# A change to a kernel

A Trainium2 kernel in Tile. Each change is traced through the code before it is run; then its result is given, and at the end why.

## The inputs

From the reference program:

~~~python
D_MODEL = 1024
BATCH = 1
SEQ = 1024
DEPTH = 1
MEM_LEN = 256
RMS_EPS = 1e-6
SB_HEADS = 16
SB_HEAD_DIM = 64
SB_WIDTH = SB_HEADS * SB_HEAD_DIM
SB_BLOCK = 128
SSM_EXPAND = 2
SSM_INNER = SSM_EXPAND * D_MODEL
SSM_HEAD_DIM = 64
SSM_HEADS = SSM_INNER // SSM_HEAD_DIM
SSM_GROUPS = 4
SSM_STATE = 128
SSM_CONV = 4
SSM_CHUNK = 128
SSM_CONV_DIM = SSM_INNER + 2 * SSM_GROUPS * SSM_STATE
XA_HEADS = 4
XA_HEAD_DIM = D_MODEL // XA_HEADS
FFN_HIDDEN = ((8 * D_MODEL + 767) // 768) * 256
IN_SIZES = (SB_WIDTH, SB_WIDTH, SB_WIDTH, SSM_INNER, SSM_CONV_DIM, SSM_HEADS, D_MODEL, D_MODEL)
IN_WIDTH = 3 * SB_WIDTH + SSM_INNER + SSM_CONV_DIM + SSM_HEADS + 2 * D_MODEL
kernel_name = "hybrid_stickbreak_ssd_gated_block"
_drawn_inputs = setup_inputs
def setup_inputs(seed: int = 0) -> dict:
    key = jax.random.key(seed)
    ks = jax.random.split(key, 32)
    f32 = jnp.float32
    def dense(k, shape, fan_in):
        return jax.random.normal(k, shape, f32) * (fan_in ** -0.5)
    def gain(k, shape):
        return 1.0 + 0.02 * jax.random.normal(k, shape, f32)
    dt0 = jnp.exp(jax.random.uniform(ks[5], (DEPTH, SSM_HEADS), f32,
                                     minval=math.log(1e-3), maxval=math.log(1e-1)))
    dt_bias = dt0 + jnp.log(-jnp.expm1(-dt0))
    a_log = jnp.log(jax.random.uniform(ks[6], (DEPTH, SSM_HEADS), f32, minval=1.0, maxval=16.0))
    return {
        "x": jax.random.normal(ks[0], (BATCH, SEQ, D_MODEL), f32),
        "mem": jax.random.normal(ks[1], (BATCH, MEM_LEN, D_MODEL), f32),
        "g_pre_mix": gain(ks[2], (DEPTH, D_MODEL)),
        "w_in": dense(ks[3], (DEPTH, D_MODEL, IN_WIDTH), D_MODEL),
        "conv_w": dense(ks[4], (DEPTH, SSM_CONV, SSM_CONV_DIM), SSM_CONV),
        "conv_b": 0.01 * jax.random.normal(ks[7], (DEPTH, SSM_CONV_DIM), f32),
        "dt_bias": dt_bias,
        "a_log": a_log,
        "d_skip": 1.0 + 0.1 * jax.random.normal(ks[8], (DEPTH, SSM_HEADS), f32),
        "g_ssm_norm": gain(ks[9], (DEPTH, SSM_INNER)),
        "w_br_att": dense(ks[10], (DEPTH, SB_WIDTH, D_MODEL), SB_WIDTH),
        "w_br_ssm": dense(ks[11], (DEPTH, SSM_INNER, D_MODEL), SSM_INNER),
        "w_mix_out": dense(ks[12], (DEPTH, D_MODEL, D_MODEL), D_MODEL),
        "g_post_mix": gain(ks[13], (DEPTH, D_MODEL)),
        "g_pre_xa": gain(ks[14], (DEPTH, D_MODEL)),
        "g_mem": gain(ks[15], (DEPTH, D_MODEL)),
        "w_xq": dense(ks[16], (DEPTH, D_MODEL, D_MODEL), D_MODEL),
        "w_xkv": dense(ks[17], (DEPTH, D_MODEL, 2 * D_MODEL), D_MODEL),
        "w_xo": dense(ks[18], (DEPTH, D_MODEL, D_MODEL), D_MODEL),
        "g_post_xa": gain(ks[19], (DEPTH, D_MODEL)),
        "g_pre_ffn": gain(ks[20], (DEPTH, D_MODEL)),
        "w_gu": dense(ks[21], (DEPTH, D_MODEL, 2 * FFN_HIDDEN), D_MODEL),
        "w_down": dense(ks[22], (DEPTH, FFN_HIDDEN, D_MODEL), FFN_HIDDEN),
        "g_post_ffn": gain(ks[23], (DEPTH, D_MODEL)),
    }
def setup_inputs(seed=0):
    import zlib
    import numpy as np
    out = dict(_drawn_inputs(seed))
    spreads = {}
    factors = {'conv_b': 6.044,
     'g_ssm_norm': 4.316,
     'g_post_mix': 3.446,
     'g_pre_xa': 4.465,
     'g_mem': 3.002,
     'g_post_xa': 12.957,
     'g_pre_ffn': 11.753,
     'g_post_ffn': 23.603}
    for name, (base, spread) in spreads.items():
        noise = np.random.default_rng([zlib.crc32(name.encode()), seed]).standard_normal(out[name].shape)
        drawn = base * np.exp(spread * noise) if base else spread * noise
        out[name] = __import__('jax').numpy.asarray(drawn.astype(out[name].dtype))
    for name, factor in factors.items():
        out[name] = (out[name] * factor).astype(out[name].dtype)
    return out
~~~

## The kernel

This version passes the check below. Parts that the changes do not touch are left out, as marked.

~~~python
from contextlib import ExitStack
import concourse.bass as bass
import concourse.tile as tile
from concourse import mybir
from concourse.masks import make_identity
from concourse._compat import with_exitstack
F32 = mybir.dt.float32
F32R = mybir.dt.float32r
BF16 = mybir.dt.bfloat16
AF = mybir.ActivationFunctionType
ALU = mybir.AluOpType
PSUM = bass.MemoryType.PSUM
DRAM = bass.MemoryType.DRAM
P = 128
S = 1024
D = 1024
KT = D // P
NCH = S // P
HALF = 512
EPS = 1e-6
C_Q, C_K, C_V, C_Z = 0, 1024, 2048, 3072
C_X, C_DT, C_GA = 5120, 8192, 8224
NH, HD = 16, 64
NG, GH = 4, 8
FFN = 2816
NF = FFN // P
ML = 256
FILL_LEFT, FILL_RIGHT = 96, 224
BIG, FAR = 3.0e38, -(2.0 ** 120)
@with_exitstack
def hybrid_block(ctx, tc, a, out, dbg=None):
    nc = tc.nc
    V, A, G, T = nc.vector, nc.scalar, nc.gpsimd, nc.tensor
    def pool(stack, name, bufs=1, space=None, side=None):
        kw = {} if space is None else {"space": space}
        if side is not None:
            kw["side"] = side
        if space is not DRAM:
            kw["reuse_waits"] = "tile"
        return stack.enter_context(tc.tile_pool(name=name, bufs=bufs, **kw))
    uid = [0]
    def mk(pl, shape, dt, tag, bufs=None):
        uid[0] += 1
        kw = {} if bufs is None else {"bufs": bufs}
        return pl.tile(shape, dt, tag=tag, name=f"{tag}_{uid[0]}", **kw)
    dram = pool(ctx, "scratch", 1, DRAM)
    def scr(name, shape, dt=F32):
        return dram.tile(shape, dt, tag=name, name=name)
    x_in, w_in = a["x"][0], a["w_in"][0]
    xs_d = [scr(f"xs_d{g}", [S, HALF]) for g in range(NG)]
    zs_d = scr("zs_d", [S, 2048])
    bf_d = scr("bf_d", [NG, P, S])
# ... lines 53 to 58 stand in the diff
    key_d = scr("key_d", [2, 32, S])
    end_d = scr("end_d", [1, NCH, 32])
    dt_d = scr("dt_d", [32, S])
    hb_d = [scr(f"hb_d{i}", [P, 4, HALF]) for i in range(2)]
    kT_d = scr("kT_d", [P, KT, ML])
    vx_d = scr("vx_d", [ML, D])
    gu_d = scr("gu_d", [FFN, S])
    x2_d = scr("x2_d", [S, D])
    x3_d = scr("x3_d", [S, D])
    u_d = scr("u_d", [4, P, HALF])
    dts_d = scr("dts_d", [2, P, S // 4])
    turn = [0]
    def hi_sb(o, i, eng=None):
        if eng is None:
            turn[0] += 1
            eng = "pa"[turn[0] % 2]
        if eng == "p":
            G.tensor_scalar(o, i, 1.0, 0.0, ALU.mult, ALU.add)
        elif eng == "v":
            V.tensor_copy(o, i)
        else:
            A.activation(o, i, AF.Copy)
    def lo_of(o, i, hi, eng=V):
        eng.tensor_tensor(o, i, hi.bitcast(F32), ALU.subtract)
    def mm3(ps, sh, sl, mh, ml, start, stop):
        first = T.matmul(ps, sh, mh, start=start, stop=False)
        T.matmul(ps, sh, ml, start=False, stop=False)
        T.matmul(ps, sl, mh, start=False, stop=stop)
        return first
    def load_split(wp, src, shape, rb=3, eng=None):
        raw = mk(wp, shape, F32, "wraw", bufs=rb)
        nc.sync.dma_start(raw, src)
        hi = mk(wp, shape, F32R, "whi")
        lo = mk(wp, shape, F32R, "wlo")
        hi_sb(hi, raw, eng)
        lo_of(lo, raw, hi)
        return hi, lo
    def colblock(w, c0, n=P):
        return w[:, c0:c0 + n].rearrange("(k p) f -> p k f", p=P)
    cp = pool(ctx, "const")
    ident = mk(cp, [P, P], F32, "ident")
    make_identity(nc, ident)
    rows = {"conv_b": 0, "g_ssm_norm": 24}
    prmT = mk(cp, [P, 256], F32, "prmT")
    def columns(pp, tag, sp, stag):
        both = mk(sp, [P, 4, P], F32, stag)
        prm = [both[:, i] for i in range(2)]
        G.memset(both[:, 0:2], 0.0)
        nc.sync.dma_start(prm[0][0:96, :], a["conv_w"][0].rearrange("t (f p) -> (t f) p", p=P))
        for nm, n in (("conv_b", 24), ("g_ssm_norm", 16)):
            nc.sync.dma_start(prm[1][rows[nm]:rows[nm] + n, :], a[nm][0].rearrange("(f p) -> f p", p=P))
        for i, t in enumerate(prm):
            ps = mk(pp, [P, 4, P], F32, tag)[:, 0]
            T.transpose(ps, t, ident)
            A.activation(prmT[:, i * P:(i + 1) * P], ps, AF.Copy)
        nc.sync.dma_start(dsk, a["d_skip"][0].partition_broadcast(P))
    def pcol(nm, k):
        c = P + rows[nm] + k
        return prmT[:, c:c + 1]
    def cw(t, f):
        return prmT[:, t * 24 + f:t * 24 + f + 1]
    dsk = mk(cp, [P, 32], F32, "dsk")
    mhalf = mk(cp, [P, 1], F32, "mhalf")
    G.memset(mhalf, -0.5)
    mone = mk(cp, [P, 1], F32, "mone")
    G.memset(mone, -1.0)
    warm = mk(cp, [P, 1], F32, "warm")
    A.activation(warm, mone, AF.Square)
    stats = pool(ctx, "stats", 16)
    def filler(name, bytes_, side=None):
        mk(pool(ctx, name, side=side), [P, bytes_ // 4], F32, name)
    filler("fill_l", FILL_LEFT)
    filler("fill_r", FILL_RIGHT, "right")
    def rstd_of(ms):
        r = mk(stats, [P, 1], F32, "rstd")
        G.tensor_scalar(r, ms, EPS, None, ALU.add)
        G.tensor_tensor(r, r, mhalf, ALU.pow)
        return r
    def pre_norm(psp, xt, yt, gbc, outs):
        ms = mk(stats, [P, 1], F32, "ms")
        A.activation(yt, xt, AF.Square, scale=D ** -0.5, accum_out=ms)
        V.scalar_tensor_tensor(yt, xt, rstd_of(ms), gbc, ALU.mult, ALU.mult)
        for kh, (hi, lo) in enumerate(outs):
# ... lines 142 to 145 left out
            V.tensor_tensor(lo, pt, hi.bitcast(F32), ALU.subtract)
# ... lines 147 to 150 left out
    def winograd_weights(rawp, sfp, swp, loads, pool_ops=0):
# ... lines 152 to 159 left out
        G.tensor_tensor(s2, s1, a11, ALU.subtract)
        G.tensor_tensor(s3, a11, a21, ALU.subtract)
        G.tensor_tensor(s4, a12, s2, ALU.subtract)
# ... lines 163 to 166 left out
        for i, t in enumerate((a11, s1, s2, a12, s3, s4, a22)):
            w = both[i][:, 0], both[i][:, 1]
            on_pool = i < pool_ops
            hi_sb(w[0], t, "p" if on_pool else "a")
            lo_of(w[1], t, w[0], G if on_pool else V)
# ... lines 172 to 181 left out
    def winograd_pair(psp, ws, hb, y):
# ... lines 183 to 197 left out
        acc3(pa_, wa22, hb["t4"], False, True)
        return pa_
    HB = ("b11", "b21", "b22", "t1")
    HT = ("t2", "t3", "t4")
    LATE_GATES = 4
    with ExitStack() as pa:
# ... lines 204 to 214 left out
        def block(rp, r0, c0):
            ts = []
            for j in range(2):
                t = mk(rp, [P, 2, HALF], F32, "zr")
                nc.sync.dma_start(t, w_in[r0 + j * 256:r0 + (j + 1) * 256, c0:c0 + HALF].rearrange("(k p) f -> p k f", p=P))
# ... lines 220 to 223 left out
        def product(ps, ts, nm, first, last):
            bh, bl = hb[nm]
            def step(k):
                def run():
# ... lines 228 to 230 left out
                    hi_sb(wh, raw, "a")
                    lo_of(wl, raw, wh)
# ... lines 233 to 247 left out
        with ExitStack() as p1:
# ... lines 249 to 268 left out
            hi_sb(wdh, wd, "p")
            lo_of(wdl, wd, wdh, G)
# ... lines 271 to 281 left out
            def put(nm, c, t, eng=V):
                hi, lo = (x[:, :, c * P:(c + 1) * P] for x in hb[nm])
                A.activation(hi, t, AF.Copy)
                eng.tensor_tensor(lo, t, hi.bitcast(F32), ALU.subtract)
                return hi, lo
            def dt_raw(c, q):
                du = mk(mt4, [32, P], F32, "du")
                pdt = mk(psp, [P, HALF], F32, "pdt", bufs=1)
# ... lines 290 to 294 left out
            def first_half(c):
                q = []
                for kh, nm in enumerate(("b11", "b21")):
                    q.append(put(nm, c, turned(xts[c], kh)))
                return lambda: dt_raw(c, q)
            def second_half(c):
# ... lines 301 to 303 left out
                t1, t2, t3, t4_ = [mk(tt, [P, 4, P], F32, "tc") for _ in range(4)]
                A.activation(t3, x12, AF.Copy)
                V.tensor_tensor(t1, x12, b11[0], ALU.subtract)
                V.tensor_tensor(t1, t1, b11[1], ALU.subtract)
                q12 = [mk(bt, [P, 4, P], F32R, n) for n in ("b12h", "b12l")]
                hi_sb(q12[0], t3, "a")
                lo_of(q12[1], t3, q12[0], G)
                for i in range(2):
                    nc.sync.dma_start(hb_d[i][:, :, cs], q12[i].bitcast(F32))
                V.tensor_tensor(t3, x22, t3, ALU.subtract)
                V.tensor_tensor(t2, x22, t1, ALU.subtract)
                q22 = put("b22", c, x22)
                put("t1", c, t1, G)
                V.tensor_tensor(t4_, b21[0], t2, ALU.subtract)
# ... lines 318 to 320 left out
                put("t4", c, t4_, G)
                return lambda: dt_raw(c + 4, (q12, q22))
            def v_out(c, i, x, to):
                A.activation(to, x, AF.Copy)
                nc.sync.dma_start(v_d[1 + c * P:1 + (c + 1) * P, i * HALF:(i + 1) * HALF], to)
# ... lines 326 to 337 left out
            def ahead(c0, out_, keep):
                st = {}
                def load():
                    st["w"] = block(rv, 0, c0), block(rv, 512, c0)
                def open_():
                    st["ps"] = [mk(psa, [P, HALF], F32, "ma") for _ in range(4)]
# ... lines 344 to 373 left out
            for i, s in enumerate(steps_v + steps_z):
# ... lines 375 to 386 left out
        with ExitStack() as p1:
# ... lines 388 to 394 left out
            for i in range(2):
                nc.sync.dma_start(v_d[0:1, i * HALF:(i + 1) * HALF], zrow[0:1])
# ... lines 397 to 403 left out
            def put_v(c, i, x):
                vt = mk(op, [P, S], F32, "zo")[:, 0:HALF]
                A.activation(vt, x, AF.Copy)
                nc.sync.dma_start(v_d[1 + c * P:1 + (c + 1) * P, i * HALF:(i + 1) * HALF], vt)
            def dt_chain():
                QT = S // 4
                aneg, dtb = [mk(cp, [P, 1], F32, n) for n in ("aneg", "dtb")]
                rooms = [mk(kp, [P, HALF], F32, "zk") for _ in range(4)]
# ... lines 412 to 447 left out
                for j, t in enumerate((dtf, acs)):
# ... lines 449 to 452 left out
                tied(V.tensor_tensor(key, keep, acs, ALU.subtract))
                for (src, dst), (hi, lo) in zip(((acs, sum_d), (key, key_d)), ((u, e), (rc, q_))):
                    hi, lo = hi.bitcast(F32R), lo.bitcast(F32R)
                    V.tensor_copy(hi, src)
                    lo_of(lo, src, hi)
                    for j, t in enumerate((hi, lo)):
# ... lines 459 to 461 left out
            def token_major(j, c0, put, i0, early=False, beside=()):
                beside = iter(beside)
                bb = ((psa, "ma"), (psb, "mb"))[::1 if j % 2 == 0 else -1]
                def bank(x):
                    pl, tag = bb[x]
                    return [mk(pl, [P, HALF], F32, tag) for _ in range(4)]
# ... lines 468 to 470 left out
                def times(*args):
                    for f in product(*args):
                        f()
                        next(beside, None)
                if not early:
                    b11_, b21_, b22_, b12_ = block(rv, 0, c0), block(rp, 0, c0 + HALF), block(rp, 512, c0 + HALF), block(rv, 512, c0)
                    pa_ = bank(0)
                    times(pa_, b11_, "b11", True, False)
                else:
                    b21_, b22_, b11_, b12_ = block(rp, 0, c0 + HALF), block(rp, 512, c0 + HALF), block(rv, 0, c0), block(rv, 512, c0)
                    u = us[j]
                    if u is None:
                        u = [mk(zu, [P, HALF], F32, "zu") for _ in range(4)]
                        for c in range(4):
                            nc.sync.dma_start(u[c], u_d[c])
                s1 = [mk(rp, [P, 2, HALF], F32, "zr") for _ in range(2)]
# ... lines 487 to 489 left out
                both(lambda q: E_.tensor_tensor(s3[q], b11_[q], b21_[q], ALU.subtract))
                s2 = b11_
                both(lambda q: E_.tensor_tensor(s2[q], s1[q], b11_[q], ALU.subtract))
                if not early:
                    u = copied(pa_)
                pb_ = bank(1)
                times(pb_, s2, "t2", True, True)
                if not early:
                    times(pa_, b12_, "b21", False, True)
                s4 = b12_
                both(lambda q: G.tensor_tensor(s4[q], b12_[q], s2[q], ALU.subtract))
                for c in range(4):
                    V.tensor_tensor(u[c], u[c], pb_[c], ALU.add)
                pb_ = bank(1)
                times(pb_, s1, "t1", True, False)
                if not early:
                    for c in range(4):
                        put(c, i0, pa_[c])
                pa_ = bank(0)
                times(pa_, s3, "t3", True, False)
                w = []
                for c in range(4):
                    w.append(mk(kp, [P, HALF], F32, "zk"))
                    V.tensor_tensor(w[c], u[c], pb_[c], ALU.add)
                times(pb_, s4, "b22", False, True)
                for c in range(4):
                    V.tensor_tensor(w[c], w[c], pa_[c], ALU.add)
                    put(c + 4, i0 + 1, w[c])
                times(pa_, b22_, "t4", False, True)
                for c in range(4):
                    x = mk(kp, [P, HALF], F32, "zk")
                    V.tensor_tensor(x, u[c], pb_[c], ALU.add)
                    put(c + 4, i0, x)
                for c in range(4):
                    V.tensor_tensor(u[c], u[c], pa_[c], ALU.add)
                    put(c, i0 + 1, u[c])
            token_major(0, C_V, put_v, 0, True)
            token_major(1, C_Z, put_z, 0, True, dt_chain())
            token_major(2, C_Z + 2 * HALF, put_z, 2)
        pz.close()
        ph = ExitStack()
        dtp = pool(ph, "dtp", side="right")
        dtm = mk(dtp, [P, NCH, 32], F32, "dtm")
        acm = mk(dtp, [P, NCH, 32], F32, "acm")
        eam = mk(dtp, [P, NCH, 32], F32, "eam")
        wm = mk(dtp, [P, NCH, 32], F32, "wm")
        cdm = mk(dtp, [P, NCH, 32], F32, "cdm")
        with ExitStack() as p1:
            rp = pool(p1, "xraw", 3, side="right")
            sfp = pool(p1, "xsf", 3, side="right"), pool(p1, "xsf4", 1, side="right")
            swp = pool(p1, "xsw", 9)
            t4 = pool(p1, "t4b", 6)
            t2 = pool(p1, "t2c", 2)
            dts = mk(pool(p1, "dts"), [P, 2, S // 4], F32, "dts")
            psp = pool(p1, "psx0", 6, PSUM)
            ps1 = pool(p1, "ps1b", 2, PSUM)
            def adjacent(c0):
                def loads(r, kh):
                    yield r.rearrange("p k b f -> p k (b f)"), w_in[kh * 512:(kh + 1) * 512, c0:c0 + 2 * P].rearrange("(k p) f -> p k f", p=P)
                return loads
            pend = []
            def tail(f, acc):
                dst = xs_d[f // 4][:, (f % 4) * P:(f % 4 + 1) * P] if f < 16 else bt_d[f - 16]
                for half in range(2):
                    pt = mk(ps1, [P, HALF], F32, "tr")
                    for c in range(4):
                        cc = half * 4 + c
                        T.transpose(pt[:, c * P:(c + 1) * P], acc[:, cc * P:(cc + 1) * P], ident)
                    st = mk(t2, [P, HALF], F32, "b2")
                    A.activation(st, pt, AF.Copy)
                    nc.sync.dma_start(dst[half * HALF:(half + 1) * HALF].rearrange("(c p) f -> p c f", p=P),
                                      st.rearrange("p (c f) -> p c f", f=P))
            def conv(f, y):
                acc = mk(t4, [P, S], F32, "b4")
                A.activation(acc, y, AF.Identity, scale=cw(3, f), bias=pcol("conv_b", f))
                for sh in (1, 2, 3):
                    V.scalar_tensor_tensor(acc[:, sh:], y[:, :S - sh], cw(3 - sh, f), acc[:, sh:], ALU.mult, ALU.add)
                A.activation(y, acc, AF.Sigmoid)
                V.tensor_tensor(acc, acc, y, ALU.mult)
                if 16 <= f < 20:
                    nc.sync.dma_start(bf_d[f - 16], acc)
                if f >= 20:
                    nc.sync.dma_start(cf_d[f - 20], acc)
                else:
                    pend.append((f, acc))
# ... lines 575 to 581 stand in the diff
                p = winograd_pair(psp, ws, hb, ys)
                while pend:
                    tail(*pend.pop(0))
# ... lines 585 to 590 stand in the diff
            order = [t[2] for t in sorted(order, key=lambda t: t[:2])]
            order.remove(gts[-1])
            order.append(gts[-1])
            def dt_columns():
                for i, dst in enumerate((dtm, acm)):
                    src = dts[:, i]
                    ps = mk(ps1, [P, HALF], F32, "tr")
                    for j in range(2):
                        T.transpose(ps[:, j * P:(j + 1) * P], src[:, j * P:(j + 1) * P], ident)
                        V.tensor_copy(dst.rearrange("p (q j) h -> p j q h", j=2)[:, j],
                                      ps[:, j * P:(j + 1) * P].rearrange("p (q h) -> p q h", h=32))
                nc.sync.dma_start(end_d, acm[P - 1:P])
                nc.sync.dma_start(cdm, end_d[0].partition_broadcast(P))
                A.activation(eam, acm, AF.Exp)
                V.tensor_tensor(wm, cdm, acm, ALU.subtract)
                A.activation(wm, wm, AF.Exp)
                V.tensor_tensor(wm, wm, dtm, ALU.mult)
# ... lines 608 to 617 stand in the diff
            for i in range(2):
                nc.sync.dma_start(b12[i].bitcast(F32), hb_d[i])
            quarters = [[hb["b11"], b12], [hb["b21"], hb["b22"]]]
            def hT(k, half):
                return tuple(t[:, k % 4, :] for t in quarters[k // 4][half])
        pa2.close()
        with ExitStack() as p2:
            wp = pool(p2, "w2", 2, side="right")
            vp = pool(p2, "vp", 2, side="right")
            t2 = pool(p2, "t2b", 2, side="right")
            cb_ = pool(p2, "cst2", 1, side="right")
            bp = pool(p2, "beta", 4, side="right")
            wt = pool(p2, "wt", 4, side="right")
            qk = pool(p2, "qk", 4, side="right")
            psm = pool(p2, "psm", 2, PSUM)
            psc = pool(p2, "psc", 3, PSUM)
            pst = pool(p2, "pst", 2, PSUM)
            psv = pool(p2, "psv", 1, PSUM)
            mask = mk(cb_, [P, S], BF16, "mask")
            V.memset(mask, 0.0)
            G.affine_select(mask[:, S - P:], mask[:, S - P:], [[-1, P]], ALU.is_gt, 1.0, base=0, channel_multiplier=1)
            marks = []
            PIN = 8
            FQ = 1
            def dense(c0, evac):
                st = {}
                def first():
                    st["w"] = load_split(wp, colblock(w_in, c0), [P, KT, P], 1)
                def part(half, kk):
                    def run():
                        if kk == 0:
                            st["ps"] = mk(psm, [P, HALF], F32, "mm")
                        whi, wlo = st["w"]
                        for k in range(kk * FQ, kk * FQ + FQ):
                            ins = mm3(st["ps"], whi[:, k, :], wlo[:, k, :], *hT(k, half), k == 0, k == KT - 1)
                            if k == kk * FQ and len(marks) >= PIN:
                                issue_behind(ins, marks[-PIN])
                        if kk == KT // FQ - 1:
                            evac(st["ps"], half)
                    return run
                return [first] + [part(half, kk) for half in range(2) for kk in range(KT // FQ)]
            heads = {}
            def qk_proj(hp):
                for j in range(2):
                    heads[2 * hp + j] = {}
                def ev_q(ps, half):
                    sl = slice(half * HALF, (half + 1) * HALF)
                    for j in range(2):
                        hd = heads[2 * hp + j]
                        if half == 0:
                            hd["q"] = mk(qk, [P, S], F32R, "qs")
                        pj = ps[j * HD:(j + 1) * HD]
                        q = hd["q"]
                        A.activation(q[0:HD, sl], pj, AF.Copy)
                        V.tensor_tensor(q[HD:P, sl], pj, q[0:HD, sl].bitcast(F32), ALU.subtract)
                def ev_k(ps, half):
                    sl = slice(half * HALF, (half + 1) * HALF)
                    for j in range(2):
                        hd = heads[2 * hp + j]
                        if half == 0:
                            hd["kh"] = mk(qk, [P, S], F32R, "kh")
                            hd["kl"] = mk(qk, [P, S], F32R, "kl")
                        pj = ps[j * HD:(j + 1) * HD]
                        kh, kl = hd["kh"], hd["kl"]
                        A.activation(kh[0:HD, sl], pj, AF.Copy)
                        V.tensor_tensor(kl[0:HD, sl], pj, kh[0:HD, sl].bitcast(F32), ALU.subtract)
                        nc.sync.dma_start(kh[HD:P, sl].bitcast(F32), kh[0:HD, sl].bitcast(F32))
                        nc.sync.dma_start(kl[HD:P, sl].bitcast(F32), kl[0:HD, sl].bitcast(F32))
                return dense(C_Q + hp * P, ev_q), dense(C_K + hp * P, ev_k)
            def gate_proj(gi):
                def ev(ps, half):
                    gt = mk(t2, [P, HALF], F32, "gt")
# ... lines 690 to 714 stand in the diff
                    ns_.append(nt)
                    for s0 in range(0, L, HALF):
                        s1 = min(L, s0 + HALF)
                        ps = mk(psc, [P, HALF], F32, "sc")[:, :s1 - s0]
                        T.matmul(ps, hd["q"][:, b * P:(b + 1) * P], hd["kh"][:, s0:s1], start=True, stop=False)
                        marks.append(T.matmul(ps, hd["q"][:, b * P:(b + 1) * P], hd["kl"][:, s0:s1], start=False, stop=True))
                        A.activation(nt[:, s0:s1], ps, AF.Sigmoid, scale=-(HD ** -0.5))
                    V.tensor_tensor_scan(nt[:, 0:L][:, ::-1], nt[:, 0:L][:, ::-1], mask[:, S - L:][:, ::-1], 1.0, ALU.mult, ALU.max)
                return run
            ots = {}
            LAG = 3
            def values(h, half, ns_):
                st = {}
                ni = 4 * (half + 1)
                def tr(i):
                    t0 = max(0, i - 4 * half)
                    pt = mk(pst, [P, HALF], F32, "tr")
                    for tb in range(t0, 4):
                        T.transpose(pt[:, tb * P:(tb + 1) * P], ns_[tb][:, i * P:(i + 1) * P], ident)
                    wh = mk(wt, [P, HALF], F32R, "wth")
                    wl = mk(wt, [P, HALF], F32R, "wtl")
                    A.activation(wh[:, t0 * P:], pt[:, t0 * P:], AF.Identity, bias=mone)
                    V.scalar_tensor_tensor(wl[:, t0 * P:], pt[:, t0 * P:], -1.0, wh[:, t0 * P:].bitcast(F32), ALU.add, ALU.subtract)
                    st[i] = (wh, wl, t0 * P)
                def av(i):
                    if i == 0:
                        st["po"] = mk(psv, [P, HALF], F32, "av")
                    po, vt = st["po"], heads[h]["v"]
                    wh, wl, off = st[i]
                    T.matmul(po[:, off:], vt[:, i, :], wh[:, off:], start=i == 0, stop=False)
                    marks.append(T.matmul(po[:, off:], vt[:, i, :], wl[:, off:], start=False, stop=i == ni - 1))
                    if i == ni - 1:
                        hp, j = h // 2, h % 2
                        if (hp, half) not in ots:
                            ots[hp, half] = mk(t2, [P, HALF], F32, "oT")
                        o = ots[hp, half]
                        tmp = mk(t2, [P, HALF], F32, "gt")[0:HD]
                        A.activation(tmp, po[HD:P], AF.Copy)
                        V.tensor_tensor(o[j * HD:(j + 1) * HD], po[0:HD], tmp, ALU.add)
                        if j == 1:
                            nc.sync.dma_start(o_d[hp * P:(hp + 1) * P, half * HALF:(half + 1) * HALF], o)
                def step(i):
                    def run():
                        if i < ni:
                            tr(i)
                        if i >= LAG:
                            av(i - LAG)
                    return run
                return [step(i) for i in range(ni + LAG)]
            def interleave(*lists):
                items = []
                for n, (l, a0, a1) in enumerate(lists):
                    for i, f in enumerate(l):
                        items.append((a0 + (a1 - a0) * (i + 0.5) / len(l), n, f))
                for _, _, f in sorted(items, key=lambda t: t[:2]):
                    f()
            def qk_quanta(hp):
                if hp >= NH // 2:
                    return [[]] * 4
                q, k = qk_proj(hp)
                n = KT // FQ + 1
                return [q[:n], q[n:] + k[:1], k[1:n], k[n:]]
            for q in qk_quanta(0):
                for f in q:
                    f()
            NM = 2 * NH
            ns_ = {m: [] for m in range(NM)}
            nxt = qk_quanta(1)
            interleave(([scores(0, 0, tb, ns_[0]) for tb in range(4)], 0, 0.7), (nxt[0], 0, 1))
            late = [f for gi in range(16 - LATE_GATES, 16) for f in gate_proj(gi)]
            for m in range(NM):
                h, half = m // 2, m % 2
                hp, r = m // 4, m % 4
                s1 = [scores((m + 1) // 2, (m + 1) % 2, tb, ns_[m + 1]) for tb in range(4)] if m + 1 < NM else []
                if r == 3:
                    nxt = qk_quanta(hp + 2)
                dn = nxt[(r + 1) % 4]
                if m >= NM - 5:
                    n = -(-len(late) // (NM - m))
                    dn, late = late[:n], late[n:]
                interleave((values(h, half, ns_[m]), 0, 1), (s1, 0, 0.7), (dn, 0, 1))
    accp = pool(ctx, "a8", 4)
    acc_ = [mk(accp, [P, 2, S], F32, "a8") for _ in range(4)]
    acc = [acc_[f // 2][:, f % 2, :] for f in range(KT)]
    with ExitStack() as p3:
# ... lines 800 to 802 left out
        t4 = pool(p3, "s4p", 3)
# ... lines 804 to 809 left out
        def bc(t, c, g, n=HD):
            return t[:, c, g * GH:(g + 1) * GH].unsqueeze(2).to_broadcast([P, GH, n])
        def v3(t, n=HD):
# ... lines 813 to 828 left out
        G.affine_select(u, u, [[0, 4], [1, P]], ALU.is_gt, 0.0, base=0, channel_multiplier=-1)
# ... lines 830 to 832 left out
        def open_four(g, q):
# ... lines 834 to 838 left out
            bfm = d["bfm"] = mk(sm, [P, HALF], F32, "bfm", bufs=1)
            nc.sync.dma_start(bfm, bf_d[g][:, cols])
            cfm = d["cfm"] = mk(sm, [P, HALF], F32, "cfm", bufs=1)
            nc.sync.dma_start(cfm, cf_d[g][:, cols])
            btm = mk(sm, [P, 4, P], F32, "btm", bufs=1)
# ... lines 844 to 846 left out
            hi_sb(bh, btm, "a")
            lo_of(bl, btm, bh)
            ch = d["ch"] = mk(sm, [P, HALF], F32R, "ch")
            cl = d["cl"] = mk(sm, [P, HALF], F32R, "cl")
            hi_sb(ch, cfm, "a")
            lo_of(cl, cfm, ch)
            pm = mk(ps, [P, 4, P], F32, "dec", bufs=2)
# ... lines 854 to 859 left out
        def prep(n):
            g, c = divmod(n, NCH)
# ... lines 862 to 875 left out
            seg = d["seg"] = mk(t4, [P, GH, P], F32, "s4")
            for j in range(2):
                hs = slice(4 * j, 4 * j + 4)
                pe = mk(ps, [P, 4, P], F32, "dec", bufs=2)
# ... lines 880 to 883 left out
            if c < NCH - 1:
# ... lines 885 to 887 left out
                xwh = d["xwh"] = mk(t2, [P, HALF], F32R, "s2r", bufs=4)
                xwl = d["xwl"] = mk(t2, [P, HALF], F32R, "s2r", bufs=4)
                hi_sb(xwh, xw, "a")
                lo_of(xwl, xw, xwh)
        def states(n):
            g, c = divmod(n, NCH)
            d, gd = chk[n], grp[g]
            if c == NCH - 1:
# ... lines 896 to 907 left out
            hi_sb(sth, state, "a")
            lo_of(stl, state, sth)
            gd["st", c + 1] = (sth, stl)
        def outp(n):
            g, c = divmod(n, NCH)
# ... lines 913 to 918 left out
            G.tensor_tensor(v3(y), v3(xs), dsk[:, g * GH:(g + 1) * GH].unsqueeze(2).to_broadcast([P, GH, HD]), ALU.mult)
# ... lines 920 to 926 left out
            for h in range(GH - 1, -1, -1):
                hs = slice(max(0, h * HD - 32), (h + 1) * HD)
# ... lines 929 to 933 left out
            junk = mk(t2, [P, HALF], BF16, "junk", bufs=1)
# ... lines 935 to 938 left out
        def flip(n):
            g, c = divmod(n, NCH)
# ... lines 941 to 952 left out
            V.tensor_tensor(gd["ol", half][:, :, sl], pt, oh.bitcast(F32), ALU.subtract)
# ... lines 954 to 956 left out
        def branch_load(g, fh, kk):
# ... lines 958 to 963 left out
            for j in range(2):
# ... lines 965 to 967 left out
                V.scalar_tensor_tensor(w[:, k, 1], raw[:, j], gain, w[:, k, 0].bitcast(F32), ALU.mult, ALU.subtract)
        def branch(g, half, f):
# ... lines 970 to 973 left out
            pb = mk(ps, [P, HALF], F32, "mm", bufs=2)
# ... lines 975 to 986 left out
        def memory(m):
# ... lines 988 to 992 left out
            for kh in range(2):
                pt = mk(ps, [P, 4, P], F32, "mm", bufs=2)
# ... lines 995 to 998 left out
                V.tensor_tensor(mlo[:, ks, cs], pt, mh[:, ks, cs].bitcast(F32), ALU.subtract)
        def mem_quanta():
            st = {"n": 0}
            def two_loads(src, k):
# ... lines 1003 to 1009 left out
                hi_sb(hi, raw, "a")
                lo_of(lo, raw, hi)
# ... lines 1012 to 1016 left out
            def kpart(f, q):
                def run():
                    if q == 0:
                        st["p"] = mk(ps, [P, HALF], F32, "mm", bufs=2)
# ... lines 1021 to 1035 left out
            def vpart(n, kk, m):
                def run():
                    if kk == 0:
                        st["pv", m] = mk(ps, [P, HALF], F32, "mm", bufs=2)
# ... lines 1040 to 1055 left out
            for i, ps_ in enumerate(parts):
# ... lines 1057 to 1069 left out
        NN = NG * NCH
        loads = {}
        for g in range(NG):
            for i, (fh, kk) in enumerate(((0, 0), (0, 1), (1, 0), (1, 1))):
                loads.setdefault(g * NCH + AHEAD + 3 + i, []).append((g, fh, kk))
        todo = []
        for n in range(-AHEAD, NN + 4):
# ... lines 1077 to 1081 left out
            if todo and todo[0][0] <= n:
                todo.pop(0)[1]()
# ... lines 1084 to 1089 left out
            if todo and todo[0][0] <= n:
                todo.pop(0)[1]()
            if 0 <= n - 2 < NN:
                flip(n - 2)
                if (n - 2) % 4 == 3:
                    g, c = divmod(n - 2, NCH)
                    fs = list(range(KT)) if c == 3 else list(range(4, KT)) + list(range(4))
                    todo += [(n + 2, lambda g=g, hf_=c // 4, f=f: branch(g, hf_, f)) for f in fs]
        for t in todo:
            t[1]()
    ph.close()
    def big_weight(wb, w, npool=0):
        wh, wl = [], []
        for k in range(KT):
            raw = mk(wb, [P, D], F32, "wraw", bufs=2)
            nc.sync.dma_start(raw, w[k * P:(k + 1) * P, :])
            both = mk(wb, [P, 2, D], F32R, f"bw{k}", bufs=1)
            wh.append(both[:, 0, :])
            wl.append(both[:, 1, :])
            hi_sb(wh[k], raw, "p" if k < npool else None)
            lo_of(wl[k], raw, wh[k], G if k < npool else V)
# ... lines 1111 to 1113 left out
    with ExitStack() as p4:
# ... lines 1115 to 1119 left out
        def branch_weights(f):
            both = mk(wp, [P, 2, KT, P], F32R, f"both{f % 2}")
            raw = mk(wp, [P, KT, P], F32, "wraw", bufs=2)
            nc.sync.dma_start(raw, colblock(a["w_br_att"][0], f * P))
            hi_sb(both[:, 0], raw, None if f else "a")
            lo_of(both[:, 1], raw, both[:, 0])
# ... lines 1126 to 1128 left out
        for k in range(KT):
            oh.append(mk(op, [P, S], F32R, f"oh{k}"))
            ol.append(mk(op, [P, S], F32R, f"ol{k}"))
            for half in range(2):
# ... lines 1133 to 1135 left out
                hi_sb(oh[k][:, sl], t, "a")
                lo_of(ol[k][:, sl], t, oh[k][:, sl])
# ... lines 1138 to 1156 left out
    def out_proj(half, act, w, t4, psp, x_src, x_dst, gpost, gpre, nxt):
        wh, wl = w
        for ci in range(4):
            c = half * 4 + ci
            cs = slice(ci * P, (ci + 1) * P)
            xt = mk(t4, [P, D], F32, "x4")
# ... lines 1163 to 1169 left out
            yt = mk(t4, [P, D], F32, "x4")
# ... lines 1171 to 1182 left out
    t4 = pool(xt4, "t4x", 3)
    psx = ExitStack()
    psp = pool(psx, "psx", 2, PSUM)
    def quad(pl, tag):
        return [tuple(mk(pl, [P, 4, HALF], F32R, tag) for _ in range(2)) for _ in range(2)]
    def wq_load(rawp, tag, src, rb=None, eng=None):
# ... lines 1189 to 1192 left out
        hi_sb(hi, raw, eng)
        lo_of(lo, raw, hi)
# ... lines 1195 to 1206 left out
    with ExitStack() as q1:
# ... lines 1208 to 1210 left out
        for half in range(2):
            sl = slice(half * HALF, (half + 1) * HALF)
            mg.append(quad(h2, "h2"))
            for k in range(KT):
                hi, lo = mg[half][k // 4]
                hi_sb(hi[:, k % 4, :], acc[k][:, sl], "a")
                lo_of(lo[:, k % 4, :], acc[k][:, sl], hi[:, k % 4, :])
        hx = [quad(accp, "a8")]
        out_proj(0, mg[0], wmix, t4, psp, x_in, x2_d, gpost, gpre, hx[0])
        hx.append(quad(h2, "h2"))
        out_proj(1, mg[1], wmix, t4, psp, x_in, x2_d, gpost, gpre, hx[1])
# ... lines 1222 to 1225 left out
    with ExitStack() as q2:
# ... lines 1227 to 1240 left out
        for f in range(KT):
            held[f] = wqs[f] if f < 2 else wq_load(t4, "x4", colblock(a["w_xq"][0], f * P))
# ... lines 1243 to 1248 left out
        def soft(half, h):
            pt = prob[half, h] = mk(prp, [P, 4, ML], F32, "prob")
            mx = mk(stats, [P, 4], F32, "mx", bufs=4)
            sm_ = mk(stats, [P, 4], F32, "sm", bufs=4)
# ... lines 1253 to 1264 left out
        def turn_(half, h):
            for mt in range(2):
# ... lines 1267 to 1271 left out
                V.tensor_tensor(lo, pt, hi.bitcast(F32), ALU.subtract)
                pT[half, h, mt] = hi, lo
        def mix(half, h, out):
            for d in range(2):
# ... lines 1276 to 1281 left out
                V.tensor_tensor(lo[:, kk % 4, :], po, hi[:, kk % 4, :].bitcast(F32), ALU.subtract)
# ... lines 1283 to 1287 left out
        for m in range(2):
            t = mk(t4, [P, D], F32, "x4")
# ... lines 1290 to 1292 left out
            hi_sb(vh[m], t, "a")
            lo_of(vl[m], t, vh[m])
        steps = [(half, h) for half in range(2) for h in range(4)]
        turn_(0, 0)
        for i, (half, h) in enumerate(steps):
# ... lines 1298 to 1302 left out
    with ExitStack() as q3:
# ... lines 1304 to 1308 left out
        out_proj(0, ox[0], wxo, t4, psp, x2_d, x3_d, gpost, gpre, hf[0])
        hf.append(quad(h2, "h2"))
        out_proj(1, ox[1], wxo, t4, psp, x2_d, x3_d, gpost, gpre, hf[1])
        with behind(marks[NCH + AFTER_O]):
            wgu = [wq_load(wbig, "wraw", colblock(a["w_gu"][0], c0), 2, "a") for c0 in (0, FFN)]
# ... lines 1314 to 1320 left out
    with ExitStack() as q4:
# ... lines 1322 to 1327 left out
        def gated(f, half, gate, up):
            sg = mk(t2, [P, HALF], F32, "t2")
            A.activation(sg, gate, AF.Sigmoid)
            V.tensor_tensor(sg, sg, gate, ALU.mult)
            V.tensor_tensor(sg, sg, up, ALU.mult)
            nc.sync.dma_start(gu_d[f * P:(f + 1) * P, half * HALF:(half + 1) * HALF], sg)
        def standard(f):
            ws = wgu if f == 0 else [wq_load(rp, "wr", colblock(w_gu, c0 + f * P)) for c0 in (0, FFN)]
            for half in range(2):
                gate, up = pre if f == half == 0 else [proj(w, hf[half]) for w in ws]
                gated(f, half, gate, up)
        b11, b21 = hf[0]
        b12, b22 = hf[1]
        t1, t2_, t3 = [tuple(mk(pl, [P, 4, HALF], F32R, tag) for _ in range(2))
                       for pl, tag in ((h2, "h2"), (h2, "h2"), (tx, "tx"))]
        def whole(pair, k, eng):
            t = mk(t2, [P, HALF], F32, "t2")
            eng.tensor_tensor(t, pair[0][:, k, :].bitcast(F32), pair[1][:, k, :].bitcast(F32), ALU.add)
            return t
        def split(t, pair, k):
            hi_sb(pair[0][:, k, :], t, "a")
            lo_of(pair[1][:, k, :], t, pair[0][:, k, :])
        def combos(k):
            x11, x12, x22 = [whole(b, k, V) for b in (b11, b12, b22)]
            V.tensor_tensor(x11, x12, x11, ALU.subtract)
            split(x11, t1, k)
            V.tensor_tensor(x12, x22, x12, ALU.subtract)
            split(x12, t3, k)
            V.tensor_tensor(x22, x22, x11, ALU.subtract)
            split(x22, t2_, k)
# ... lines 1358 to 1362 left out
        t4n = tuple(mk(h2, [P, 4, HALF], F32R, "h2") for _ in range(2))
        for k in range(4):
            x21, x = whole(b21, k, V), whole(t2_, k, V)
            V.tensor_tensor(x21, x21, x, ALU.subtract)
            split(x21, t4n, k)
        hw = dict(b11=b11, b21=b21, b22=b22, t1=t1, t2=t2_, t3=t3, t4=t4n)
# ... lines 1369 to 1376 left out
        def split_rows(raw, i, j):
# ... lines 1378 to 1382 left out
            hi_sb(hi, raw, "a")
            lo_of(lo, raw, hi)
# ... lines 1385 to 1388 left out
        for i in range(2):
            o0.append([])
            for j, src in enumerate((gu_d, w_dn)):
# ... lines 1392 to 1395 left out
    with q6, ExitStack() as q5:
# ... lines 1397 to 1403 left out
        yac_ = [mk(accp, [P, 2, D], F32, "a8") for _ in range(4)]
        yac = [yac_[c // 2][:, c % 2, :] for c in range(NCH)]
        bank = [0]
        def banks():
            bank[0] ^= 1
            return [mk(psp, [P, HALF], F32, "dn" + "ab"[bank[0]]) for _ in range(4)]
        def rows(t, f, n=1):
            return t[f * P:(f + n) * P, :].rearrange("(j p) s -> p j s", p=P)
        def plain(ps, ops, c, n, start, stop):
            cs, ns = slice(c * P, (c + 1) * P), slice(n * HALF, (n + 1) * HALF)
            for i, ((gh, gl), (dh, dl)) in enumerate(ops):
# ... lines 1415 to 1418 left out
        for c in range(NCH):
# ... lines 1420 to 1426 left out
        def group(fs, first, last=False):
# ... lines 1428 to 1442 left out
            for i, (g, d) in enumerate(raws):
# ... lines 1444 to 1448 left out
            def operands(i, nm):
# ... lines 1450 to 1453 left out
                elif nm == "5":
                    t = q["5"] = tmp()
                    G.tensor_tensor(t[:, 0], q["a21"], q["a22"], ALU.add)
                    E_.tensor_tensor(t[:, 1], q["b12"], q["b11"], ALU.subtract)
                    src = t
                elif nm == "6":
                    t = q["6"] = tmp()
                    G.tensor_tensor(t[:, 0], q["5"][:, 0], q["a11"], ALU.subtract)
                    E_.tensor_tensor(t[:, 1], q["b22"], q["5"][:, 1], ALU.subtract)
                    src = t
                elif nm == "3":
                    t = q["3"] = tmp()
                    G.tensor_tensor(t[:, 0], q["a12"], q["6"][:, 0], ALU.subtract)
                    G.tensor_tensor(t[:, 1], q["b21"], q["6"][:, 1], ALU.subtract)
                    src = t[:, 0], q["b22"]
                elif nm == "7":
                    t = tmp()
                    G.tensor_tensor(t[:, 0], q["a11"], q["a21"], ALU.subtract)
                    G.tensor_tensor(t[:, 1], q["b22"], q["b12"], ALU.subtract)
# ... lines 1473 to 1477 left out
                if isinstance(src, tuple):
                    for j in range(2):
                        hi_sb(o[:, 0, j], src[j], "a")
                        lo_of(o[:, 1, j], src[j], o[:, 0, j])
                else:
                    hi_sb(o[:, 0], src, "a")
                    lo_of(o[:, 1], src, o[:, 0])
                return o
            def product(ps, nm, start, stop, into, after=None, ops=None):
                if ops is None:
# ... lines 1488 to 1492 left out
                for c, i in ci:
                    o, cs = ops[i], slice(c * P, (c + 1) * P)
                    st, sp = start and i == 0, stop and i == n - 1 and after is None
# ... lines 1496 to 1498 left out
                    if i == n - 1:
                        if after is not None:
# ... lines 1501 to 1505 left out
                        if after is not None:
# ... lines 1507 to 1540 left out
        def banks_of(b):
            return [mk(psp, [P, HALF], F32, "dn" + "ab"[b]) for _ in range(4)]
# ... lines 1543 to 1575 left out
        def end_load():
# ... lines 1577 to 1579 left out
            for i in range(2):
                ends.append(tuple(split_rows(r[:, i], i, j) for j, r in enumerate(r2)))
# ... lines 1582 to 1585 left out
    if dbg is not None:
# ... lines 1587 to 1610 left out
~~~

## The check

Each version is built for the chip and then run in the instruction-level simulator with its race detector on. The run must end, and the outputs must be finite and agree with the reference within bounds. A version can fail by a data race, a semaphore race, a deadlock, NaN or inf, wrong values, a read of memory that it has not written, or a refusal by the build. The simulator fills memory that was never written with NaN and refuses most reads of bytes that still belong to an earlier tile. Tile gives a tile its slot at its first write; tiles of one tag take their slots in the order in which the code first writes them, while other ready work may be reordered; a deadlock over slots is found when the kernel is built. The race detector takes semaphore waits and drains, with what follows from them, as order. Queue order serves between TensorE's matmuls and transposes, except in the row-tile case below; on another engine it does not order a compute instruction's write after an earlier compute instruction's read, whatever the distance. It also counts as data races, when nothing orders them, two engines on one PSUM bank and 32-partition quadrant, reads included; two matmuls from different row tiles of one tiling mode into one bank and quadrant; and two Pool instructions in which different Q7 cores both read or both write the same 16 partitions, the cores being counted from each operand's start partition. A wait on an engine's compute instruction covers its earlier compute instructions. Most reads of SBUF or PSUM bytes last written under another tensor's name are refused, padding included.

## Change 1, to the kernel above

~~~diff
--- before.py
+++ after.py
@@ -53,6 +53,7 @@
     cf_d = scr("cf_d", [NG, P, S])
     bt_d = [scr(f"bt_d{g}", [S, P]) for g in range(NG)]
     v_d = scr("v_d", [S + 1, D])
+    dv_d = scr("dv_d", [S, NH * P])
     g_d = scr("g_d", [2 * D, S])
     o_d = scr("o_d", [D, S])
     sum_d = scr("sum_d", [2, 32, S])
@@ -575,7 +576,22 @@
             def gate(f, y):
                 A.activation(y, y, AF.Sigmoid)
                 nc.sync.dma_start(g_d[f * P:(f + 1) * P, :], y)
-            def pair(c0, f, fin, npool):
+            def differences(hp):
+                va, vb = [mk(t4, [P, S], F32, "b4") for _ in range(2)]
+                for t, r in ((va, 0), (vb, 1)):
+                    nc.sync.dma_start(t.rearrange("p (c d) -> p c d", d=P),
+                                      v_d[r:S + r, hp * P:(hp + 1) * P].rearrange("(c p) d -> p c d", p=P))
+                def split():
+                    V.tensor_tensor(va, va, vb, ALU.subtract)
+                    dv = va.rearrange("p (c d) -> p c d", d=P)
+                    for j, t in enumerate((vb, va)):
+                        vt = t.bitcast(F32R).rearrange("p (c d) -> p c d", d=P)
+                        hi_sb(vt[:, :, 0:HD], dv[:, :, j * HD:(j + 1) * HD], "a")
+                        lo_of(vt[:, :, HD:P], dv[:, :, j * HD:(j + 1) * HD], vt[:, :, 0:HD])
+                        h = 2 * hp + j
+                        nc.sync.dma_start(dv_d[:, h * P:(h + 1) * P].rearrange("(c p) d -> p c d", p=P), vt.bitcast(F32))
+                return split
+            def pair(c0, f, fin, npool, beside=()):
                 ws = winograd_weights(rp, sfp, swp, adjacent(c0), npool)
                 y = [mk(t4, [P, S], F32, "b4") for _ in range(2)]
                 ys = [[t[:, 0:HALF], t[:, HALF:S]] for t in y]
@@ -585,6 +601,8 @@
                 A.activation(ys[1][0], p, AF.Copy)
                 fin(f, y[0])
                 fin(f + 1, y[1])
+                for h in beside:
+                    differences(h)()
             jobs = [(C_X + f * P, f, conv) for f in list(range(16, 24, 2)) + list(range(0, 16, 2))]
             gts = [(C_GA + f * P, f, gate) for f in range(0, 16 - LATE_GATES, 2)]
             order = [(-(-(i + 0.5) / len(l)), n, j) for n, l in enumerate((jobs, gts)) for i, j in enumerate(l)]
@@ -608,10 +626,13 @@
                 A.activation(cdm, cdm, AF.Exp)
             for j in range(2):
                 nc.sync.dma_start(dts[:, j], dts_d[j])
+            todo = NH // 2
             for i, j in enumerate(order):
                 if i == 8:
                     dt_columns()
-                pair(*j, 3 if i == 0 else 0)
+                n = 0 if j[2] is not gate else 2 if todo > 5 else 1
+                pair(*j, 3 if i == 0 else 0, range(NH // 2 - todo, NH // 2 - todo + n))
+                todo -= n
             while pend:
                 tail(*pend.pop(0))
             b12 = tuple(mk(hp_, [P, 4, HALF], F32R, "t1" + s) for s in "hl")
@@ -690,25 +711,14 @@
                     A.activation(gt, ps, AF.Sigmoid)
                     nc.sync.dma_start(g_d[gi * P:(gi + 1) * P, half * HALF:(half + 1) * HALF], gt)
                 return dense(C_GA + gi * P, ev)
-            dvs = {}
-            def differences(h):
-                j = h % 2
-                if j == 0:
-                    va, vb = [mk(vp, [P, NCH, P], F32, n, bufs=1) for n in ("va", "vb")]
-                    for t, r in ((va, 0), (vb, 1)):
-                        nc.sync.dma_start(t, v_d[r:S + r, h * HD:(h + 2) * HD].rearrange("(c p) d -> p c d", p=P))
-                    G.tensor_tensor(va, va, vb, ALU.subtract)
-                    dvs[0] = va
-                dv = dvs[0][:, :, j * HD:(j + 1) * HD]
-                vt = mk(vp, [P, NCH, P], F32R, "v")
-                hi_sb(vt[:, :, 0:HD], dv, "p")
-                lo_of(vt[:, :, HD:P], dv, vt[:, :, 0:HD], G)
-                heads[h]["v"] = vt
+            def values_of(h):
+                vt = heads[h]["v"] = mk(vp, [P, NCH, P], F32R, "v")
+                nc.sync.dma_start(vt.bitcast(F32), dv_d[:, h * P:(h + 1) * P].rearrange("(c p) d -> p c d", p=P))
             def scores(h, half, tb, ns_):
                 def run():
                     hd = heads[h]
                     if half == 0 and tb == 0:
-                        differences(h)
+                        values_of(h)
                     b = half * 4 + tb
                     L = (b + 1) * P
                     nt = mk(bp, [P, (half + 1) * HALF], F32, f"n{half}")
~~~

### Trace

1. The hunks, in diff order.
   - `dv_d`: a new DRAM scratch tile, [1024, 2048] F32, tag and name `dv_d`.
   - New `differences(hp)` in the `p1` block. It takes two `t4` tiles of tag `b4` ([128, 1024] F32, 6 slots), reads `v_d` and writes `dv_d`. `pair` gains a `beside` parameter.
   - `pair` ends with `differences(h)()` for each `h` in `beside`.
   - The job loop gains `todo`, `n` and a range of head pairs.
   - In `p2`, the old `differences(h)`, its `va`/`vb` tiles in `vp`, and its Pool work go. `values_of(h)` loads tag `v` (2 slots) from `dv_d` by DMA.

2. Is every column of `dv_d` written before `p2` reads it? `LATE_GATES = 4`, so `gts` covers `range(0, 12, 2)`, which is 6 gate jobs, and `jobs` has 4 + 8 = 12 conv jobs. `order.remove(gts[-1])` followed by `append` keeps all 18. Each element of `order` is `(c0, f, fin)`, so `j[2] is not gate` tests the function itself. Gate by gate:
   - todo 8, n 2, range(0, 2)
   - todo 6, n 2, range(2, 4)
   - todo 4, n 1, pair 4
   - todo 3, pair 5
   - todo 2, pair 6
   - todo 1, pair 7, leaving todo 0

   Eight pairs times two heads cover h = 0..15, hence columns 0..2047. Each store covers all 1024 rows (c = 0..7, p = 0..127). Conv jobs get an empty range. No hole remains.

3. Is `v_d` complete at the first `differences`? Its writers are `nc.sync.dma_start(v_d[0:1, ...], zrow[0:1])` for row 0, then `v_out` and `put_v` for the other rows. All stand in blocks before the `p1` that holds `pair`. The old read was later still; the new one remains behind every writer in code order. `v_d` is a tracked tile, so each load waits for the stores' completion semaphores. That matters because, as the Trainium skill's DMA page says, two DMAs on one queue are not ordered by that queue. Some lines of the writers are left out, but the old code read the same complete range.

4. Are the values the same? Old columns were `h * HD:(h + 2) * HD` with even h; new ones are `hp * P:(hp + 1) * P`, equal for h = 2hp. `va` reads rows 0..1023 and `vb` rows 1..1024, so `va - vb` is the previous row minus the current one, as before. The rounding to F32R moves from Pool to ScalarE, and `lo_of` takes the remainder of whatever `hi` holds.

5. Does reusing `va` and `vb` as outputs destroy an input?
   - j = 0: `t` is `vb`, already consumed by the subtraction. ScalarE writes `vb` columns 0:64 of each 128 from `va` 0:64; VectorE writes `vb` 64:128 as `va` 0:64 minus `vb` 0:64. `va` is intact.
   - j = 1: `t` is `va`. ScalarE writes `va` 0:64 from `va` 64:128, disjoint columns. The overwritten half was needed only by j = 0, whose reads precede it in code. VectorE then writes `va` 64:128 as `va` 64:128 minus `va` 0:64.

   The last has output and first input at identical addresses, element by element. It is a `tensor_tensor`, which the VectorE page gives no 2-port mode, so the split-half overlap hazard of that page cannot occur. The pair (vb, va) is in the only order that works, and it is the order written.

6. What orders those accesses across engines? The subtraction (V) → hi of j 0 (A): read after write on `va` and write after read on `vb`. That hi → lo of j 0 (V): reads `vb` 0:64. Lo of j 0 → hi of j 1 (A): write after V's read of `va` 0:64. That hi → lo of j 1 (V). The lo of j 0 also overwrites `vb` 64:128, which V's own subtraction read; queue order would not suffice, but the chain V → A → V passes through semaphore waits. The lo of j 1 has the same chain. Each store reads both halves, so it follows its lo and, through it, its hi. The `bitcast` views name the same tile, so tracking holds.

7. Can six `b4` slots deadlock? A conv pair takes y0, y1, acc0, acc1. The accs stay until the next pair's `tail`, which runs after `winograd_pair`.
   - Trip 0 (conv): slots 0–3.
   - Trip 1 (gate, n = 2): y's take 4, 5. Then `tail` frees acc slots 2, 3, and conv has already finished with 0, 1. First `va`, `vb` take 0, 1; the second set takes 2, 3.
   - Next conv: y's take 4, 5, freed by the gate's stores; its accs take 0, 1 after the `dv_d` stores.
   - A following conv: y's take 2, 3, tails free 0, 1, accs take 4, 5, freed by the previous y's.
   - Single-difference gate after a conv: 2 accs and 2 y's leave two slots for `va`, `vb`; nothing then remains pending.
   - Last trip (gate): its pending accs are flushed before its own `differences(7)`.

   The greatest need while a release lies ahead in the code is 2 held accs plus 2 y's, leaving two slots whose occupants were finished earlier. Every other slot waits only for earlier instructions, so no cycle forms.

8. Are the new operands legal? The subtraction and splits are fp32/F32R in SBUF on all 128 partitions, with dim 0 as the partition step and later dims (8, 64) inside the row. Both inputs start at partition 0, so no cross-quadrant pair. DMAs touch only DRAM and SBUF, with F32 on both sides through `vt.bitcast(F32)`, so no cast is asked of the SP queue. Runs are 512 bytes, 1024 of them over 16 engines, far below 65,535 descriptors each.

9. Is `values_of` sound? It writes the entire [128, 8, 128] F32R tile through an F32 view, the form that `kh[HD:P, sl].bitcast(F32)` uses for another matmul operand. `av` reads `vt[:, i, :]`, hi in 0:64 and lo in 64:128, the layout stored. Head h+1's load starts during m = 2h+1 and needs the slot of head h-1, whose last `av` stands in m = 2h-1. Two slots suffice.

10. What did the removed block carry? Its Pool subtraction and splits fed only `heads[h]["v"]`; the waits on them are replaced by a wait on the load, which itself follows the `dv_d` stores. `vp` shrinks by 8 KiB per partition and `p1` gains no tile, so space does not grow. No remaining printed line names `dvs` or the old `differences`.

11. Weighing: no fault was met. The riskiest access is the in-place j = 1 split of `va`; it is closed by the order `enumerate((vb, va))` with the chain of step 6. Next comes slot pressure on `b4`, closed by the tails running before `differences` in `pair`. Left-out lines leave a small residue. The forecast is that the check will pass.

Verdict before the run: it passes the check (chance of passing: 88 in 100).

### Result

The version passed the check. It also gave the right result on a Trainium2 chip.

## Why change 1 passed

A near version produced NaN or inf:

~~~text
NonfiniteError: dv_d_69 has 131072 nan elements, 100%
~~~

From that version to this one:

~~~diff
--- before.py
+++ after.py
@@ -631,5 +631,5 @@
                 if i == 8:
                     dt_columns()
-                n = 0 if j[2] is not gate else 2 if todo > 6 else 1
+                n = 0 if j[2] is not gate else 2 if todo > 5 else 1
                 pair(*j, 3 if i == 0 else 0, range(NH // 2 - todo, NH // 2 - todo + n))
                 todo -= n
~~~

The easiest place to break was coverage: head h's value operand now comes from `dv_d[:, h * P:(h + 1) * P]`, and those columns exist only if a gate job has called `differences(h // 2)`. There are six gate jobs (`range(0, 16 - LATE_GATES, 2)`). With `todo > 5` they take 2, 2, 1, 1, 1, 1 pairs, which makes 8, all of `NH // 2`, so all 2048 columns are stored.

With `todo > 6` they take 2, 1, 1, 1, 1, 1, which makes 7. Pair 7 is never split, so heads 14 and 15, columns 1792 to 2047, stay unwritten. The simulator fills such memory with NaN. The message fits one load by `values_of`: 1024 rows × 128 columns = 131072 elements, all NaN; likely head 14, which is first in code order. The rule, that memory read must have been written, comes from the check's text; the count comes from the code.

The other risk, splitting `va` in place, is kept right by `enumerate((vb, va))`: head j = 0 goes to `vb`, and `va` is overwritten only after j = 0 has used its half. The opposite order was not run.

The trace in hindsight. Step 2 decided it: its gate-by-gate table reaches todo 0 with eight pairs, and the near version shows what one pair fewer does. Two wordings are false. Step 10 says "`p1` gains no tile", but each `differences` call makes two new tiles of tag `b4`; what does not grow is the tag's six slots, so its conclusion on space stands. Step 7 says that a conv pair's accs stay until the next pair's `tail`; for f from 20 to 23 `conv` stores `acc` to `cf_d` and appends nothing to `pend`, so those accs wait only for their stores and the slots come free sooner, which leaves its conclusion standing. Step 3 rested partly on left-out lines for the earlier `v_d` writers, and step 7 on the left-out body of `winograd_pair` for when the `y` tiles are first written. The pass settles both doubts for the simulator, and the chip gave the right result.

To carry over. When work is moved from its consumer into a quota spread over other jobs, run the quota over every job by hand and check that the total covers each slice that is later read.
